# A change to a kernel

A Trainium2 kernel in raw Bass. Each change is traced through the code before it is run; then its result is given, and at the end why.

## The inputs

From the reference program:

~~~python
D_MODEL = 1024
BATCH = 1
SEQ = 256
DEPTH = 2
DEC_BATCH = 8
DEC_SEQ = 1
PAST_LEN = 256
PAGE_SIZE = 128
N_HEADS = 8
N_KV_HEADS = 2
HEAD_DIM = 64
GROUP = N_HEADS // N_KV_HEADS
Q_W = N_HEADS * HEAD_DIM
KV_W = N_KV_HEADS * HEAD_DIM
CMP_BLOCK = 32
CMP_STRIDE = 16
CMP_HIDDEN = 128
SEL_BLOCK = 64
N_SEL = 8
WINDOW = 512
Q_BLOCK = 128
ROPE_THETA = 10000.0
SSM_WIDTH = D_MODEL // 2
SSM_GROUP = 16
SSM_GROUPS = SSM_WIDTH // SSM_GROUP
SSM_STATE = 64
SSM_CHUNK = 128
D_FF = 11 * D_MODEL // 4
CONV_W = 3
PLE_DIM = 256
EPS = 1e-6
NEG_INF = -1e30
FORCE_SCORE = 1e9
SCALE = HEAD_DIM ** -0.5
SPLIT_SIZES = (Q_W, KV_W, KV_W, KV_W, KV_W, KV_W, KV_W, 3 * N_HEADS, SSM_WIDTH, D_MODEL, D_MODEL)
N_IN = sum(SPLIT_SIZES)
kernel_name = 'nsa_s5_hybrid_decode_step'
~~~

The reference program's inputs, by name, type and shape:

~~~text
x_prompt: float32 [1, 256, 1024]
x_sample: float32 [8, 1, 1024]
cache_cmp: float32 [2, 20, 128, 2, 2, 64]
cache_sel: float32 [2, 20, 128, 2, 2, 64]
cache_win: float32 [2, 8, 256, 2, 2, 64]
state_ssm_re: float32 [2, 8, 32, 64]
state_ssm_im: float32 [2, 8, 32, 64]
state_conv: float32 [2, 8, 2, 2816]
page_table: int32 [8, 2]
p_prompt: float32 [2, 1, 256, 256]
p_sample: float32 [2, 8, 1, 256]
g_attn: float32 [2, 1024]
w_in: float32 [2, 1024, 3864]
g_q: float32 [2, 64]
g_kc: float32 [2, 64]
g_ks: float32 [2, 64]
g_kw: float32 [2, 64]
cmp_wk1: float32 [2, 32, 64, 128]
cmp_pek: float32 [2, 32, 64]
cmp_wk2: float32 [2, 128, 64]
cmp_wv1: float32 [2, 32, 64, 128]
cmp_pev: float32 [2, 32, 64]
cmp_wv2: float32 [2, 128, 64]
ssm_a_re: float32 [2, 32, 64]
ssm_a_im: float32 [2, 32, 64]
ssm_log_dt: float32 [2, 32]
ssm_b_re: float32 [2, 32, 64, 16]
ssm_b_im: float32 [2, 32, 64, 16]
ssm_c_re: float32 [2, 32, 16, 64]
ssm_c_im: float32 [2, 32, 16, 64]
ssm_d: float32 [2, 32, 16]
w_a: float32 [2, 512, 1024]
w_glu1: float32 [2, 512, 1024]
w_glu2: float32 [2, 512, 1024]
w_o: float32 [2, 1024, 1024]
g_ffn: float32 [2, 1024]
w_up: float32 [2, 1024, 5632]
conv_w: float32 [2, 3, 2816]
conv_b: float32 [2, 2816]
w_down: float32 [2, 2816, 1024]
g_ple: float32 [2, 1024]
w_ple_gate: float32 [2, 1024, 1024]
w_ple: float32 [2, 256, 1024]
~~~

## The kernel

This version passes the check below. Parts that the changes do not touch are left out, as marked.

~~~python
from contextlib import ExitStack
import concourse.bass as bass
from concourse import mybir
F32 = mybir.dt.float32
I32 = mybir.dt.int32
ALU = mybir.AluOpType
ACT = mybir.ActivationFunctionType
AX = mybir.AxisListType.X
ds = bass.ds
P = 128
D, DEPTH, SEQ, NB = 1024, 2, 256, 8
NT = SEQ + NB
KD = D // P
H, KV, HD = 8, 2, 64
QW, KVW = H * HD, KV * HD
PAGE, PAGES = 128, 2
PAST = PAGE * PAGES
CB, CS, NCMP = 32, 16, (SEQ - 32) // 16 + 1
SSMW, GC, NG, NS_ = 512, 16, 32, 64
ST = NG * NS_ // P
FF = 2816
KF = FF // P
PLE = 256
QKV = QW + 6 * KVW + 3 * H
U0, GA0 = QKV, QKV + SSMW
EPS = 1e-6
SCALE = HD ** -0.5
NEG = -1e30
NSEQ = NB + 1
KEYS = 2 * (PAST + 1) + NCMP
NEW0, CMP0 = 2 * PAST, 2 * PAST + 2
XR = 2 * NSEQ + 1
INV2PI = 0.15915494309189535
CONSTS = 16
ROUND = 12582912.0
PI2_A, PI2_B, PI2_C = 6.28125, 0.0019350051879882812, 3.0199157663446332e-07
SLOT = 2240
SLOTS = 5
QW_CHUNKS = [(256 * i, 256) for i in range(4)] + [(1024, 280)]
GATES_AT = (5, 8, 11)
ACT_PRO, DVE_PRO = 4, 4
BANKS = 3
def offsets(stages):
    at, out = 0, {}
    for name, n in stages:
        out[name] = at
        at += n
    return out, at
A_AT, ACT_LAYER = offsets((
    ("u", 4), ("qkv", 3 * len(QW_CHUNKS) + 2 * NB + 2 * len(GATES_AT)), ("pe", 1), ("states", 1),
    ("gates_rotary", 4), ("turn_qk", 9), ("cmp", 1), ("hidden", 2),
    ("v_cmp", 3), ("gates_softmax", 2), ("s_probs", 1), ("p_probs", 2 * H + 4), ("glu", KD), ("conv", 1),
    ("up", KF), ("gate_rows", 6), ("ple_in", 2), ("ple", KD), ("ple_gate", KD)))
V_AT, DVE_LAYER = offsets((
    ("params", 1), ("norm0", 1), ("c", 2), ("b", 2), ("h0", 1), ("s_drive", 1),
    ("drive", ST), ("s_gates", 1), ("k_cmp", 1), ("s_scores", 2), ("c_scores", 2), ("p_scores", 2 * H), ("w_a", KD), ("glu", KD), ("w_o", KD),
    ("norm1", 1), ("up", KF), ("down", KD), ("norm2", 1)))
def act_jobs(L, stage, n=0):
    return L * ACT_LAYER + (ACT_PRO + A_AT[stage] + n)
def dve_jobs(L, stage, n=0):
    return L * DVE_LAYER + (DVE_PRO + V_AT[stage] + n)
def caches_turned(L, s):
    return act_jobs(L, "qkv", 4 * s + 4 + 2 * sum(j <= 2 * s for j in GATES_AT))
def probs_turned(L, u):
    return act_jobs(L, "p_probs", u + u // 4 + 2)
# ... lines 66 to 83 left out
V_LOADS = 16 * (NB * PAGES + 2)
CHUNKS = weight_chunks()
NCH = len(CHUNKS)
assert NCH % SLOTS == 0
def trunk(nc, A, C, O):
    ctx = ExitStack()
    with ctx:
        def sb(name, shape, dt=F32):
            return ctx.enter_context(nc.sbuf_tensor(name, shape, dt))
        def sem(name):
            return ctx.enter_context(nc.semaphore(name))
        ring = sb("ring", [P, SLOTS, SLOT])
        hT = sb("hT", [P, KD, NT])
        xn = sb("xn", [P, KD, NT])
        z = sb("z", [P, 3, QKV])
        vpast = sb("vpast", [P, 2, NB, PAGES, KVW])
        prompt_cmp = sb("prompt_cmp", [P, 4 * KVW])
        R1 = sb("R1", [P, KF * NT])
        kall = sb("kall", [P, NB * KEYS])
        sg = sb("sg", [P, 2, KD, NT])
        kT = sb("kT", [P, 2, SEQ])
        qpad = sb("qpad", [P, NB * 64 + 64])
        Sf = sb("Sf", [P, 6 * SEQ])
        PT = sb("PT", [P, 2, 2, 2, SEQ])
# ... lines 108 to 111 left out
        BT = sb("BT", [P, 2, 4, P])
        CT = sb("CT", [P, 2, 4, P])
# ... lines 114 to 139 left out
        GX = sb("GX", [P, 2, 2 + NT])
# ... lines 141 to 146 left out
        c_ccos = sb("c_ccos", [P, NCMP])
        c_csin = sb("c_csin", [P, NCMP])
        c_cmask = sb("c_cmask", [P, 2, 2, NCMP])
        c_ones = sb("c_ones", [P, P])
        c_gmask = sb("c_gmask", [P, 2])
        c_rmask = sb("c_rmask", [P, 2])
        c_qmask = sb("c_qmask", [P, 4])
        c_pow = sb("c_pow", [P, 8])
        c_sel = sb("c_sel", [NB, 64])
        c_diag = sb("c_diag", [64, NB])
        c_head = sb("c_head", [64, 8])
        c_bias = sb("c_bias", [P, 2])
        xrows = R1[:, 0:3 * D].rearrange("p (t d) -> p t d", t=3)
        XT = R1[:, 0:2 * XR * P].rearrange("p (v r t) -> p v r t", v=2, r=XR)
        vpf = vpast[:].rearrange("p b s g k -> p (b s g k)")
        rot = vpf[:, 0:2048].rearrange("p (b c i t) -> p b c i t", b=2, c=2, i=2)
        rotw = vpf[:, 2048:3072].rearrange("p (w x) -> p w x", w=2)
        rot0 = vpf[:, 3072:4096].rearrange("p (c i t) -> p c i t", c=2, i=ST)
        W1 = R1[:, 2 * XR * P:2 * XR * P + 512].rearrange("p (c t) -> p c t", c=2)
        W2 = Sf[:, 2 * SEQ:4 * SEQ].rearrange("p (c t) -> p c t", c=2)
        G = kT[:]
        HH = pcw[:].rearrange("p b x -> p (b x)").rearrange("p (b c t) -> p b c t", b=2, c=2)
# ... lines 169 to 182 left out
        def S(u):
            at, nk = (0, SEQ, 3 * SEQ, 4 * SEQ)[u % 4], P * (u % 2 + 1)
            return Sf[:, at:at + 2 * nk].rearrange("p (b k) -> p b k", b=2)
# ... lines 186 to 190 left out
        SS = R1[0:64, 3072:3072 + KEYS]
        PTs = R1[:, 3632:4080]
        SP_ = R1[:, 4080:4320].rearrange("p (h n) -> p h n", h=16)
# ... lines 194 to 202 left out
        bankA = [ctx.enter_context(nc.psum_tensor(f"bank_act{i}", [P, 512], F32)) for i in range(BANKS)]
        bankV = [ctx.enter_context(nc.psum_tensor(f"bank_dve{i}", [P, 512], F32)) for i in range(BANKS)]
        bankO = ctx.enter_context(nc.psum_tensor("bank_o", [P, 512], F32))
        bankY = ctx.enter_context(nc.psum_tensor("bank_y", [P, 512], F32))
# ... lines 207 to 210 left out
        act_ready, act_freed = sem("act_ready"), sem("act_freed")
# ... lines 212 to 234 left out
        zeroed = sem("zeroed")
# ... lines 236 to 253 left out
        def _(sp):
            def cols(name, k0, nk, c0, n):
                w = A[name].rearrange("l (k p) n -> p (l k) n", p=P)
                per = A[name].shape[1] // P
                return lambda L: w[:, ds(L * per + k0, nk), c0:c0 + n]
            def heads(name, c0, n, half):
                w = A[name].rearrange("l (g c d) n -> d (l g) c n", g=KV, c=4)
                return lambda L: w[:, ds(L * KV + half, 1), :, c0:c0 + n]
            with nc.allow_non_contiguous_dma(reason="short rows"):
                sp.dma_start(c_id[:], C["ident"]).then_inc(ident_in, 16)
                for t, name in ((c_ones, "ones"), (c_pow, "pow"), (c_bias, "bias"), (c_mask, "mask"), (c_cos, "cos"), (c_sin, "sin"),
                                (c_ccos, "ccos"), (c_csin, "csin"), (c_cmask, "cmask"),
                                (c_gmask, "gmask"), (c_rmask, "rmask"), (c_qmask, "qmask"), (c_sel, "sel"),
                                (c_diag, "diag"), (c_head, "head")):
                    sp.dma_start(t[:], C[name]).then_inc(consts_in, 16)
                sp.dma_start(pt_sb[:], A["page_table"].rearrange("s (a g) -> a (s g)", a=1)).then_inc(consts_in, 16)
            with sp.Fori(0, DEPTH) as L:
                for m, (name, i) in enumerate(CHUNKS):
                    slot = m % SLOTS
                    count = L * NCH + (m + 2)
                    if name in ("u", "qkv"):
                        count = sp.to_reg(count)
                        sp.wait_ge(ident_in, 16)
                    sp.wait_ge(weights_used, count)
                    def put(k, n, off, width, src, rows=slice(0, P)):
                        dst = ring[rows, slot, 0:k * width].rearrange("p (k n) -> p k n", k=k)
                        sp.dma_start(dst[:, :, off:off + n], src).then_inc(weights_in[slot], 16)
                    if name == "cmp":
                        w = A[("cmp_wk1", "cmp_wv1")[i]].rearrange("l (j a) d f -> (a d) (l j) f", a=2)
# ... lines 283 to 311 left out
        def dmas_of(name):
            return 2 if name in ("cmp", "w_a", "glu", "up") else 1
        slot_total = [sum(16 * dmas_of(n) for n, _ in CHUNKS[s::SLOTS]) for s in range(SLOTS)]
        def slot_count(m):
            return sum(16 * dmas_of(n) for n, _ in CHUNKS[m % SLOTS:m + 1:SLOTS])
        @block.gpsimd
        def _(pool):
            def await_(what, count):
                count = pool.to_reg(count)
                pool.wait_ge(consts_in, 16 * CONSTS)
                pool.wait_ge(what, count)
            with nc.allow_non_contiguous_dma(reason="short rows"):
                pool.dma_start(xrows[:, 0:2, :], A["x_prompt"].rearrange("b (t p) d -> p (b t) d", p=P)).then_inc(x_in, 16)
                pool.dma_start(xrows[0:NB, 2, :], A["x_sample"].rearrange("s a d -> s (a d)")).then_inc(x_in, 16)
                pool.memset(qpad[:], 0.0).then_inc(zeroed, 1)
                pool.memset(GX[:, :, 0:2], 0.0).then_inc(zeroed, 1)
                with pool.Fori(0, DEPTH) as L:
                    pool.sem_clear(pool_step)
                    step = [0]
                    def link(ins):
                        step[0] += 1
                        ins.then_inc(pool_step, 1)
                        pool.wait_ge(pool_step, step[0])
                    def load(dst, src, done):
                        pool.dma_start(dst, src).then_inc(done, 16)
                    def layer(name, how, **kw):
                        return A[name].rearrange(how, **kw)
# ... lines 339 to 357 left out
                    n_pool = A["cache_sel"].shape[1]
                    def turn(src, k, i, ni, n, outs):
                        cc, sn = (cs[:, j, k, i:i + ni].unsqueeze(1).unsqueeze(3).broadcast_to([P, 2, ni, n]) for j in range(2))
                        w0, w1 = (rotw[:, j, 0:2 * ni * n].rearrange("p (c i t) -> p c i t", c=2, i=ni) for j in range(2))
                        pool.tensor_tensor(w0, src, cc, ALU.mult)
                        link(pool.tensor_tensor(w1, src, sn, ALU.mult))
                        pool.tensor_tensor(outs[0], w0[:, 0], w1[:, 1], ALU.subtract)
                        return pool.tensor_tensor(outs[1], w0[:, 1], w1[:, 0], ALU.add)
                    def small_tables():
                        await_(trig_ready, L + 1)
                        pool.memset(rot0[:, 0, :, 0:1], 1.0)
                        link(pool.memset(rot0[:, 1, :, 0:1], 0.0))
                        for k in range(5):
                            n = 1 << k
                            link(turn(rot0[:, :, :, 0:n], k, 0, ST, n, [rot0[:, c, :, n:2 * n] for c in range(2)]))
                    def tables(q):
# ... lines 374 to 377 left out
                        T = rot[:, q % 2]
# ... lines 379 to 427 left out
                    for j, (outp, outs) in enumerate(((cmp_p, cmp_s), (sel_p, sel_s), (win_p, None))):
# ... lines 429 to 432 left out
                        if outs is not None:
                            pool.dma_start(outs.rearrange("l s a v g d -> (l s) (a v g d)")[ds(L * NB, NB), :],
                                           z[0:NB, 2, c0:c0 + 256]).then_inc(rows_out, 16)
                    pool.dma_start(win_s.rearrange("l s t v g d -> (l s) (t v g d)")[ds(L * NB, NB), (PAST - 1) * 256:PAST * 256],
                                   z[0:NB, 2, 1024:1280]).then_inc(rows_out, 16)
# ... lines 438 to 443 left out
                    load(p_rows[0:NB, 2, :], A["p_sample"].rearrange("l s a k -> (l s) (a k)")[ds(L * NB, NB), :], ple_in)
                    await_(act_freed, act_jobs(L, "gate_rows", 6))
                    pool.dma_start(conv_p.rearrange("l b j f -> (l b j) f")[ds(L * 2, 2), :], gp_rows[0:2, :]).then_inc(conv_out, 16)
                    pool.dma_start(conv_s.rearrange("l s j f -> (l s) j f")[ds(L * NB, NB), 1, :], gp_rows[2:10, :]).then_inc(conv_out, 16)
                    await_(conv_out, L * 32 + 32)
                    await_(states_out, L * 64 + 64)
                await_(act_freed, act_jobs(DEPTH, "u", 3))
                await_(dve_freed, dve_jobs(DEPTH, "params", 3))
                pool.dma_start(y_prompt.rearrange("b (t p) d -> p (b t) d", p=P), xrows[:, 0:2, :]).then_inc(y_out, 16)
# ... lines 453 to 460 left out
        def _(pe):
            def small():
                pe.wait_ge(consts_in, 16 * CONSTS)
            def run(L, program, base_a, base_v):
                n_a, n_v, chunk = [0], [0], [0]
                def act_bank(few_rows=False):
                    n = n_a[0]
                    n_a[0] += 1
                    if n >= BANKS or base_a is not None:
                        count = (base_a if base_a is not None else 0) + (n - BANKS + 1 if n >= BANKS else 0)
                        if few_rows:
                            count = pe.to_reg(count)
                            small()
                        pe.wait_ge(act_freed, count)
                    return bankA[n % BANKS]
                def dve_bank(few_rows=False):
                    n = n_v[0]
                    n_v[0] += 1
                    if n >= BANKS or base_v is not None:
                        count = (base_v if base_v is not None else 0) + (n - BANKS + 1 if n >= BANKS else 0)
                        if few_rows:
                            count = pe.to_reg(count)
                            small()
                        pe.wait_ge(dve_freed, count)
                    return bankV[n % BANKS]
                def next_chunk():
                    m = chunk[0]
                    chunk[0] += 1
                    pe.wait_ge(weights_in[m % SLOTS], L * slot_total[m % SLOTS] + slot_count(m))
                    fresh[0] = True
                    return ring[:, m % SLOTS, :]
                fresh = [False]
                def mm(out, lhsT, rhs, k, nk):
                    ins = pe.matmul(out, lhsT, rhs, start=(k == 0), stop=(k == nk - 1))
                    if fresh[0]:
                        assert k < nk - 1
                        ins.then_inc(weights_used, 1)
                        fresh[0] = False
                    return ins
                program(L, act_bank, dve_bank, next_chunk, mm)
                return n_a[0], n_v[0], chunk[0]
            def prologue(L, act_bank, dve_bank, next_chunk, mm):
                pe.wait_ge(ident_in, 16)
                pe.wait_ge(x_in, 32)
                for k in range(KD):
                    bank = act_bank() if k % 2 == 0 else dve_bank()
                    for t in range(2):
                        pe.transpose(bank[:, t * P:t * P + P], xrows[:, t, k * P:k * P + P], ident)
                    pe.transpose(bank[:, SEQ:NT], xrows[0:NB, 2, k * P:k * P + P], ident[0:NB, 0:NB]).then_inc(act_ready if k % 2 == 0 else dve_ready, 1)
            def layer(L, act_bank, dve_bank, next_chunk, mm):
                small()
                pe.wait_ge(params_in, L * 112 + 112)
                pe.wait_ge(dt_rows_ready, L + 1)
# ... lines 514 to 518 left out
                def cmp_rows(rows):
                    bank = act_bank()
                    for c in range(0, 4 * P, P):
                        last = pe.transpose(bank[:, c:c + P], rows[:, c:c + P], ident)
                    last.then_inc(act_ready, 1)
                def cache_rows(j):
                    s, what = divmod(j, 2)
                    if what == 0:
                        pe.wait_ge(k_in[s % 2], L * 2 * 16 * (NB // 2) + 2 * 16 * (s // 2 + 1))
                        pe.wait_ge(kw_in[s % 2], L * 16 * (NB // 2) + 16 * (s // 2 + 1))
                        bank = act_bank()
                        for b in range(2):
                            for g in range(PAGES):
                                c = (2 * b + g) * P
                                last = pe.transpose(bank[:, c:c + P], kst[:, s % 2, b, g, :], ident)
                        last.then_inc(act_ready, 1)
                    else:
                        pe.wait_ge(cmp_in[s % 2], L * 4 * 16 * (NB // 2) + 4 * 16 * (s // 2 + 1))
                        cmp_rows(cst[:, s % 2, :])
                def sum_squares(n):
                    bank = dve_bank()
                    if n == 0:
                        for k in range(KD):
                            pe.wait_ge(squared, L * 3 * KD + k + 1)
                            last = mm(bank[:, 0:NT], c_ones[:], xn[:, k, :], k, KD)
                    else:
                        pe.wait_ge(added, L * 2 + n)
                        last = pe.matmul(bank[:, 0:NT], c_ones[:], xn[:, KD - 1, :], start=True, stop=True)
                    last.then_inc(dve_ready, 1)
                sum_squares(0)
                def normed_to(n, k):
                    pe.wait_ge(normed, L * 3 * KD + (n * KD + k + 1))
                def columns(width, tiles, rhs, nk, claim, ready, norm=None):
                    w = next_chunk()[:, 0:nk * width].rearrange("p (k n) -> p k n", k=nk)
                    for j in range(tiles):
                        bank = claim()
                        for k in range(nk):
                            if norm is not None and j == 0:
                                normed_to(norm, k)
                            last = mm(bank[:, 0:NT], w[:, k, P * j:P * j + P], rhs[:, k, :], k, nk)
                        last.then_inc(ready, 1)
# ... lines 560 to 586 left out
                def drive(i):
                    a, k = 32 * (i % 4), i // 4
                    bank = dve_bank()
                    for r in range(2):
                        last = pe.matmul(bank[:, SEQ * r:SEQ * r + SEQ], BT[a:a + 32, r, k, :], uT[a:a + 32, k, 0:SEQ],
                                         start=True, stop=True)
                    last.then_inc(dve_ready, 1)
                def outputs(i):
                    a, k = 32 * (i % 4), i // 4
                    pe.wait_ge(state_ready, L * ST + i + 1)
                    if i % 4 == 0:
                        pe.wait_ge(y_taken, L * 4 + k + 1)
                    o = bankY[a:a + 32, :]
                    for r in range(2):
                        pe.matmul(o[:, 0:SEQ], CT[:, r, k, a:a + 32], HH[:, i % 2, r, :], start=(r == 0), stop=(r == 1))
                    for r in range(2):
                        last = pe.matmul(o[:, SEQ:NT], CT[:, r, k, a:a + 32], hs[:, r, i:i + ST * (NB - 1) + 1:ST],
                                         start=(r == 0), stop=(r == 1))
                    last.then_inc(y_ready, 1)
                drive(0)
                gate_tile = [0]
                def gates(tiles):
                    for _ in range(tiles):
                        i = gate_tile[0]
                        gate_tile[0] += 1
                        if i % 2 == 0:
                            gate_w[0] = next_chunk()[:, 0:KD * 256].rearrange("p (k n) -> p k n", k=KD)
                        bank = act_bank()
                        for k in range(KD):
                            last = mm(bank[:, 0:NT], gate_w[0][:, k, P * (i % 2):P * (i % 2) + P], xn[:, k, :], k, KD)
                        last.then_inc(act_ready, 1)
                gate_w = [None]
                jobs = 0
                for c0, n in QW_CHUNKS:
                    w = next_chunk()[:, 0:KD * n].rearrange("p (k n) -> p k n", k=KD)
                    for t in range(3):
                        m = P if t < 2 else NB
                        bank = act_bank()
                        for k in range(KD):
                            last = mm(bank[0:m, 0:n], xn[:, k, P * t:P * t + m], w[:, k, :], k, KD)
                        last.then_inc(act_ready, 1)
                        cache_rows(jobs)
                        drive(jobs + 1)
                        outputs(jobs)
                        if jobs in GATES_AT:
                            gates(2)
                        jobs += 1
                cache_rows(jobs)
                outputs(jobs)
                small()
                pe.wait_ge(pe_in, L * 32 + 32)
                bank = act_bank(few_rows=True)
                for v in range(2):
                    last = pe.transpose(bank[:, 16 * v:16 * v + 16], pe_rows[:, v, :], ident[0:16, 0:16])
                last.then_inc(act_ready, 1)
                pe.wait_ge(state_ready, L * ST + ST)
                bank = act_bank()
                for r in range(2):
                    pe.transpose(bank[:, P * r:P * r + P], hs[:, r, :], ident)
                for r in range(2):
                    last = pe.transpose(bank[0:ST, 256 + P * r:256 + P * r + P], hfin[:, r, :], ident)
                last.then_inc(act_ready, 1)
                gates(4)
                for t in range(3):
# ... lines 651 to 657 left out
                    if t < 2:
                        last.then_inc(act_ready, 1)
                        small()
                        bank = act_bank(few_rows=True)
                    off = 0 if t < 2 else 4 * NB
                    for j, c0 in enumerate((768, 1024)):
                        last = pe.transpose(bank[:, off + m * j:off + m * j + m], z[0:m, t, c0:c0 + KVW], eye)
                    last.then_inc(act_ready, 1)
                    if t < 2:
                        gates(2)
                bank = dve_bank()
                pe.wait_ge(gates_ready, L + 1)
                pe.matmul(bank[0:64, 0:24], c_sel[:], bg[0:NB, 2, :], start=True, stop=True).then_inc(dve_ready, 1)
                pe.wait_ge(rows_back, L * 32 + 32)
                cmp_rows(prompt_cmp[:])
                pe.wait_ge(act_freed, act_jobs(L, "hidden"))
                for v in range(2):
                    w = next_chunk()[:, 0:16 * P].rearrange("p (j f) -> p j f", j=16)
                    bank = act_bank()
                    for j in range(16):
                        last = mm(bank[:, 0:XR * NCMP], w[:, j, :], XT[:, v, :, j:j + 8 * NCMP - 7:8], j, 16)
                    last.then_inc(act_ready, 1)
                pe.wait_ge(act_freed, act_jobs(L, "hidden", 1))
                bank = dve_bank()
                pe.wait_ge(more_in, L * 128 + 128)
# ... lines 683 to 687 left out
                last.then_inc(dve_ready, 1)
                pe.wait_ge(act_freed, act_jobs(L, "hidden", 2))
                for j in range(3):
                    bank = act_bank()
                    for i in range(3):
                        for g in range(KV):
                            c = (g * NSEQ + 3 * j + i) * NCMP
                            last = pe.matmul(bank[0:NCMP, (2 * i + g) * HD:(2 * i + g + 1) * HD], hg[:, 1, c:c + NCMP], w2[:, 2, :],
                                             start=True, stop=True)
                    last.then_inc(act_ready, 1)
                pe.wait_ge(kcmp_ready, L + 1)
                pe.wait_ge(act_freed, act_jobs(L, "v_cmp", 3))
                for c0, n in ((0, 2 * PAST), (NEW0, KEYS - NEW0)):
                    bank = dve_bank()
# ... lines 702 to 711 left out
                def head_scores(u):
                    idx, t = divmod(u, 2)
                    c, g = divmod(idx, 2)
                    bank = dve_bank()
                    n = P * (t + 1)
                    pe.matmul(bank[:, 0:2 * n], qT[64 * g:64 * g + 64, c, P * t:P * t + P], kT[64 * g:64 * g + 64, :, 0:n],
                              start=True, stop=True).then_inc(dve_ready, 1)
# ... lines 719 to 747 left out
                def turn_cmp(c):
                    bank = act_bank()
                    for g in range(KV):
                        for t in range(2):
                            last = pe.transpose(bank[0:NCMP, (2 * g + t) * P:(2 * g + t + 1) * P], SP_[:, 8 * t + 4 * g + c, :], ident)
                    last.then_inc(act_ready, 1)
                def turn_probs(u):
                    t = u % 2
                    pe.wait_ge(p_prob, L * 16 + u + 1)
                    bank = act_bank()
                    for b in range(2):
                        for k in range(t + 1):
                            c = ((t + 1) * b + k) * P
                            last = pe.transpose(bank[:, c:c + P], S(u)[:, b, P * k:P * k + P], ident)
                    last.then_inc(act_ready, 1)
# ... lines 763 to 811 left out
                for f in range(KF):
                    w = next_chunk()[:, 0:KD * 256].rearrange("p (k n) -> p k n", k=KD)
                    for half, claim, ready in ((0, act_bank, act_ready), (1, dve_bank, dve_ready)):
# ... lines 815 to 819 left out
                        last.then_inc(ready, 1)
                pe.wait_ge(act_freed, act_jobs(L, "up", KF))
                for j in range(6):
                    bank = act_bank()
                    for f in range(4 * j, min(4 * j + 4, KF)):
                        last = pe.transpose(bank[0:10, P * (f - 4 * j):P * (f - 4 * j) + P], gcol[:, f, :], ident)
                    last.then_inc(act_ready, 1)
                for o in range(KD):
                    bank = dve_bank()
                    for half in range(2):
                        w = next_chunk()[:, 0:11 * P].rearrange("p (k n) -> p k n", k=11)
                        for k in range(11):
                            kk = 11 * half + k
                            pe.wait_ge(dve_freed, dve_jobs(L, "up", kk + 1)) if o == 0 else None
                            last = mm(bank[:, 0:NT], w[:, k, :], act[:, kk, :], kk, KF)
                    last.then_inc(dve_ready, 1)
                pe.wait_ge(ple_in, L * 32 + 32)
                for k in range(2):
                    small()
                    bank = act_bank(few_rows=True)
                    for t in range(2):
                        pe.transpose(bank[:, P * t:P * t + P], p_rows[:, t, P * k:P * k + P], ident)
                    pe.transpose(bank[:, SEQ:NT], p_rows[0:NB, 2, P * k:P * k + P], ident[0:NB, 0:NB]).then_inc(act_ready, 1)
                pe.wait_ge(act_freed, act_jobs(L, "ple_in", 2))
                sum_squares(2)
                columns(D, KD, pT, 2, act_bank, act_ready)
                for i in range(4):
                    columns(256, 2, xn, KD, act_bank, act_ready, 2 if i == 0 else None)
            def epilogue(L, act_bank, dve_bank, next_chunk, mm):
                pe.wait_ge(h_done, DEPTH * KD + KD)
                for t in range(3):
                    m = P if t < 2 else NB
                    for j in range(2):
                        bank = act_bank() if j == 0 else dve_bank()
                        for k in range(4):
                            last = pe.transpose(bank[0:m, P * k:P * k + P], hT[:, 4 * j + k, P * t:P * t + m], ident)
                        last.then_inc(act_ready if j == 0 else dve_ready, 1)
            pe.sem_inc(weights_used, SLOTS)
            assert run(0, prologue, None, None)[0:2] == (ACT_PRO, DVE_PRO)
# ... lines 859 to 863 left out
        def _(act_):
            n = [0]
            def fn(out, in_, func=ACT.Copy, **kw):
                return act_.activation(out, in_, func, **kw)
            def take(base):
                act_.wait_ge(act_ready, base + (n[0] + 1))
                n[0] += 1
                return bankA[(n[0] - 1) % BANKS]
            act_.sem_inc(o_taken, 1)
            for k in range(0, KD, 2):
                fn(hT[:, k, :], take(0)[:, 0:NT]).then_inc(act_freed, 1)
            def squares(L, i, done, at, tiles=range(KD)):
                for k in tiles:
                    act_.wait_ge(done, at(k))
                    fn(xn[:, k, :], hT[:, k, :], ACT.Square).then_inc(squared, 1)
            def std(L, i):
                fn(warm[:], c_bias[:, 1:2], ACT.Sqrt)
                act_.wait_ge(dve_ready, dve_jobs(L, f"norm{i}", 1))
                fn(rstd[:], bankV[V_AT[f"norm{i}"] % BANKS][:, 0:NT], ACT.Sqrt, scale=1.0 / D, bias=c_bias[:, 0:1]).then_inc(std_ready, 1)
            act_.wait_ge(consts_in, 16 * CONSTS)
            act_.wait_ge(zeroed, 2)
            with act_.Fori(0, DEPTH) as L:
                n[0] = 0
                base = L * ACT_LAYER + ACT_PRO
                squares(L, 0, h_done, lambda k: L * KD + (k + 1))
                with nc.allow_non_contiguous_dma(reason="short rows"):
                    act_.dma_start(bst[:, 0], A["ssm_b_re"].rearrange("l (i g) s c -> (g s) (l i) c", g=2)[:, ds(L * ST, ST), :]).then_inc(smat_in, 16)
                    act_.dma_start(bst[:, 1], A["ssm_b_im"].rearrange("l (i g) s c -> (g s) (l i) c", g=2)[:, ds(L * ST, ST), :]).then_inc(smat_in, 16)
                    act_.dma_start(cst_c[:, 0], A["ssm_c_re"].rearrange("l (k g) c s -> (g c) (l k) s", g=8)[:, ds(L * 4, 4), :]).then_inc(smat_in, 16)
                    act_.dma_start(cst_c[:, 1], A["ssm_c_im"].rearrange("l (k g) c s -> (g c) (l k) s", g=8)[:, ds(L * 4, 4), :]).then_inc(smat_in, 16)
# ... lines 894 to 900 left out
                def cache_rows(j):
                    s, what = divmod(j, 2)
                    bank = take(base)
                    if what == 0:
                        fn(keys[:, s, 0:2 * PAST], bank[:]).then_inc(act_freed, 1)
                        if s + 2 < NB:
                            window_keys(s + 2)
                    else:
                        fn(XT[:, :, 0:2 * NSEQ, :].rearrange("p v (g s) t -> p v g s t", g=KV)[:, :, :, s, :],
                           bank[:].rearrange("p (v g t) -> p v g t", v=2, g=KV)).then_inc(act_freed, 1)
                win = A["cache_win"].rearrange("l s (b t) v g d -> t (l s) b v (g d)", b=PAGES)
                def window_keys(s):
                    act_.dma_start(kst[:, s % 2, 1, :, :], win[:, ds(L * NB + s, 1), :, 0, :]
                                   .rearrange("t a b k -> t (a b) k")).then_inc(kw_in[s % 2], 16)
# ... lines 915 to 917 left out
                def gates(tiles):
                    for _ in range(tiles):
                        i = gate_tile[0]
                        gate_tile[0] += 1
                        fn(sg[:, i // KD, i % KD, :], take(base)[:, 0:NT], ACT.Tanh, scale=0.5).then_inc(act_freed, 1)
                for i in range(4):
                    fn(uT[:, i, :], take(base)[:, 0:NT]).then_inc(act_freed, 1)
                jobs = 0
                for c0, w in QW_CHUNKS:
                    for t in range(3):
                        m = P if t < 2 else NB
                        dst, src = z[0:m, t, c0:c0 + w], take(base)[0:m, 0:w]
                        if c0 < QW:
                            dst = z[0:m, t, 0:QW].rearrange("p (c g d) -> p c g d", c=4, g=KV)[:, :, c0 // 256, :]
                            src = src.rearrange("p (c d) -> p c d", c=4)
                        fn(dst, src).then_inc(act_freed, 1)
                        cache_rows(jobs)
                        if jobs in GATES_AT:
                            gates(2)
                        jobs += 1
                cache_rows(jobs)
                bank = take(base)
                for v in range(2):
                    last = fn(XT[:, v, 2 * NSEQ, :].rearrange("p (r j) -> p r j", j=16),
                              bank[:, 16 * v:16 * v + 16].unsqueeze(1).broadcast_to([P, 8, 16]))
                last.then_inc(act_freed, 1)
                act_.wait_ge(act_freed, act_jobs(L, "pe", 1))
                fn(bg[:, 0:2, :], z[:, 0:2, 1280:QKV], ACT.Tanh, scale=0.5)
                fn(bg[0:NB, 2, :], z[0:NB, 2, 1280:QKV], ACT.Tanh, scale=0.5).then_inc(gates_tanh, 1)
                bank = take(base)
                fn(st_out[:], bank[:, 0:2 * P].rearrange("p (r n) -> p r n", r=2))
# ... lines 949 to 963 left out
                fn(XT[:, :, 0:2 * NSEQ, :].rearrange("p v (g s) t -> p v g s t", g=KV)[:, :, :, NB, :],
                   take(base)[:].rearrange("p (v g t) -> p v g t", v=2, g=KV)).then_inc(act_freed, 1)
                for k in range(4):
                    act_.wait_ge(y_taken, L * 4 + k + 2)
# ... lines 968 to 985 left out
                def exps(u):
                    act_.wait_ge(p_max, L * 2 * H + u + 1)
                    for b in range(2):
                        last = fn(S(u)[:, b], S(u)[:, b], ACT.Exp, bias=mx[:, u % 4, b:b + 1],
                                  accum_out=sums[:, u % 4, b:b + 1])
                    last.then_inc(p_exp, 1)
# ... lines 992 to 1023 left out
                def gelu(f):
                    act_.wait_ge(conved, L * KF + f + 1)
                    if f >= 2:
                        act_.wait_ge(dve_freed, dve_jobs(L, "up", f - 1))
                    fn(tg[:, f % 2, :], cv[:, f % 2, :], ACT.Gelu_apprx_tanh).then_inc(ff_gelu, 1)
# ... lines 1029 to 1057 left out
        def _(dve):
            n, step = [0], [0]
            def take(base):
                dve.wait_ge(dve_ready, base + (n[0] + 1))
                n[0] += 1
                return bankV[(n[0] - 1) % BANKS]
            def link(ins):
                step[0] += 1
                ins.then_inc(dve_step, 1)
                dve.wait_ge(dve_step, step[0])
            tt, ts, stt = dve.tensor_tensor, dve.tensor_scalar, dve.scalar_tensor_tensor
            MUL, ADD, SUB, MAX, MIN = ALU.mult, ALU.add, ALU.subtract, ALU.max, ALU.min
# ... lines 1070 to 1076 left out
            with dve.Fori(0, DEPTH) as L:
# ... lines 1078 to 1080 left out
                def add_squares(i, k):
                    if k >= 1:
                        dve.wait_ge(squared, L * 3 * KD + (i * KD + k + 1))
                        ins = tt(xn[:, k, :], xn[:, k - 1, :], xn[:, k, :], ADD)
                        if k < KD - 1:
                            link(ins)
                        else:
                            ins.then_inc(added, 1)
                def norm(i):
                    take(base)
                    dve.wait_ge(std_ready, L * 3 + i + 1)
                    dve.reciprocal(rstd[:], rstd[:]).then_inc(dve_freed, 1)
                    dve.wait_ge(dve_freed, base + n[0])
                    for k in range(KD):
                        stt(xn[:, k, :], hT[:, k, :], prm[:, KD * i + k:KD * i + k + 1], rstd[:], MUL, MUL).then_inc(normed, 1)
# ... lines 1096 to 1155 left out
                def over(x):
                    return x.unsqueeze(1).broadcast_to([P, NB, ST])
                def rows(x):
                    return x.rearrange("p (s i) -> p s i", s=NB)
# ... lines 1160 to 1201 left out
                def parts(t):
                    m = P if t < 2 else NB
                    return m, z[0:m, t, 0:QW].rearrange("p (h d) -> p h d", h=H), \
                        z[0:m, t, QW:1280].rearrange("p (j v g d) -> p j v g d", j=3, v=2, g=KV)[:, :, 0]
# ... lines 1206 to 1270 left out
                def scores(u):
                    t = u % 2
                    nk = P * (t + 1)
                    bank = take(base)
                    if u >= 4:
                        dve.wait_ge(act_ready, probs_turned(L, u - 4))
                    stt(S(u), bank[:, 0:2 * nk].rearrange("p (b k) -> p b k", b=2), SCALE,
                        c_mask[:, SEQ - nk:SEQ].unsqueeze(1).broadcast_to([P, 2, nk]), MUL, ADD).then_inc(dve_freed, 1)
                    dve.wait_ge(dve_freed, base + n[0])
                    dve.tensor_reduce(mx[:, u % 4, 0:2], S(u), AX, MAX, negate=True).then_inc(p_max, 1)
                def weigh(u):
                    idx, t = divmod(u, 2)
                    c, g = divmod(idx, 2)
                    h = 4 * g + c
                    nk = P * (t + 1)
                    dve.wait_ge(p_exp, L * 2 * H + u + 1)
                    f = sums[:, u % 4, 2:4]
                    link(dve.reciprocal(f, sums[:, u % 4, 0:2]))
                    link(tt(f, f, bg[:, t, 3 * h + 1:3 * h + 3], MUL))
                    tt(S(u), S(u), f.unsqueeze(2).broadcast_to([P, 2, nk]), MUL).then_inc(p_prob, 1)
# ... lines 1291 to 1333 left out
                norm(1)
                dve.wait_ge(act_freed, act_jobs(L, "conv", 1))
                def conv(f):
                    dve.wait_ge(gate_copied, L * KF + f + 1)
                    if f >= 2:
                        dve.wait_ge(ff_gelu, L * KF + f - 1)
                    x, c = GX[:, f % 2, :], cv[:, f % 2, :]
                    tap = [cvT[:, f, 16 + j:17 + j] for j in range(4)]
                    old = cvT[:, f, 0:16].rearrange("p (s j) -> p s j", j=2)
                    link(ts(c, x[:, 2:2 + NT], tap[2], tap[3], MUL, ADD))
                    stt(c[:, 0:SEQ], x[:, 1:1 + SEQ], tap[1], c[:, 0:SEQ], MUL, ADD)
                    link(stt(c[:, SEQ:NT], old[:, :, 1], tap[1], c[:, SEQ:NT], MUL, ADD))
                    stt(c[:, 0:SEQ], x[:, 0:SEQ], tap[0], c[:, 0:SEQ], MUL, ADD)
                    stt(c[:, SEQ:NT], old[:, :, 0], tap[0], c[:, SEQ:NT], MUL, ADD).then_inc(conved, 1)
                def gated(f):
                    bank = take(base)
                    dve.wait_ge(ff_gelu, L * KF + f + 1)
                    tt(act[:, f, :], tg[:, f % 2, :], bank[:, 0:NT], MUL).then_inc(dve_freed, 1)
# ... lines 1352 to 1361 left out
                for o in range(KD):
                    dve.wait_ge(act_freed, act_jobs(L, "ple_gate", o + 1))
                    link(stt(cv[:, o % 2, :], tg[:, o % 2, :], 1.0, plT[:, o, :], ADD, MUL))
                    stt(hT[:, o, :], cv[:, o % 2, :], 0.5, hT[:, o, :], MUL, ADD).then_inc(h_done, 1)
# ... lines 1366 to 1370 left out
def constants():
# ... lines 1372 to 1375 left out
    def rot(pos):
        ang = pos.astype(f)[:, None] * inv[None, :]
        co, si = np.cos(ang).astype(f), np.sin(ang).astype(f)
        return np.concatenate([co, co], 1), np.concatenate([-si, si], 1)
# ... lines 1380 to 1387 left out
    c = {
        "ident": np.eye(P), "mask": mask,
        "cos": co.reshape(3, P, HD).transpose(1, 0, 2), "sin": si.reshape(3, P, HD).transpose(1, 0, 2),
        "ccos": np.concatenate([cend.T, cend.T]), "csin": np.concatenate([send.T, send.T]),
        "cmask": np.stack([np.where(seen, 0, NEG), seen], 1),
        "ones": np.ones((P, P)),
        "gmask": np.stack([np.arange(P) < 64, np.arange(P) >= 64], 1),
        "rmask": np.stack([np.arange(P) // 16 % 2 == 0, np.arange(P) // 16 % 2 == 1], 1),
        "qmask": np.arange(P)[:, None] // 32 == np.arange(4)[None, :],
        "pow": np.tile(2.0 ** np.arange(8), (P, 1)),
        "sel": np.arange(NB)[:, None] == row[None, :] // 8,
        "diag": row[:, None] // 8 == np.arange(NB)[None, :],
        "head": row[:, None] % 8 == np.arange(8)[None, :],
        "bias": np.tile(np.array([EPS, np.pi / 2]), (P, 1)),
    }
    return {k: np.ascontiguousarray(v.astype(f)) for k, v in c.items()}
OUT_SHAPES = [(1, SEQ, D), (NB, 1, D)] + [(DEPTH, 1, SEQ, 2, KV, HD)] * 3 + [(DEPTH, 1, NG, NS_)] * 2 + \
    [(DEPTH, 1, 2, FF)] + [(DEPTH, NB, 1, 2, KV, HD)] * 2 + [(DEPTH, NB, PAST, 2, KV, HD)] + \
    [(DEPTH, NB, NG, NS_)] * 2 + [(DEPTH, NB, 2, FF)]
def kernel(**inputs):
    import numpy as np
# ... lines 1409 to 1412 left out
    for name, value in inputs.items():
        a = np.ascontiguousarray(value)
        arrays[f"in_{name}_dram"] = a
        A[name] = nc.dram_tensor(f"in_{name}_dram", a.shape, mybir.dt.from_np(a.dtype), kind="ExternalInput").ap()
    for name, a in constants().items():
        arrays[f"c_{name}_dram"] = a
        C[name] = nc.dram_tensor(f"c_{name}_dram", a.shape, F32, kind="ExternalInput").ap()
    for i, shape in enumerate(OUT_SHAPES):
        O.append(nc.dram_tensor(f"out_{i}_dram", shape, F32, kind="ExternalOutput").ap())
# ... lines 1422 to 1425 left out
~~~

## The check

Each version is built for the chip and then run in the instruction-level simulator with its race detector on. The run must end, and the outputs must be finite and agree with the reference within bounds. A version can fail by a data race, a semaphore race, a deadlock, NaN or inf, wrong values, a read of memory that it has not written, or a refusal by the build. The simulator fills memory that was never written with NaN and refuses most reads of bytes that still belong to an earlier tile.

## Change 1, to the kernel above

~~~diff
--- before.py
+++ after.py
@@ -31,7 +31,7 @@
 NEW0, CMP0 = 2 * PAST, 2 * PAST + 2
 XR = 2 * NSEQ + 1
 INV2PI = 0.15915494309189535
-CONSTS = 16
+CONSTS = 17
 ROUND = 12582912.0
 PI2_A, PI2_B, PI2_C = 6.28125, 0.0019350051879882812, 3.0199157663446332e-07
 SLOT = 2240
@@ -47,7 +47,7 @@
         at += n
     return out, at
 A_AT, ACT_LAYER = offsets((
-    ("u", 4), ("qkv", 3 * len(QW_CHUNKS) + 2 * NB + 2 * len(GATES_AT)), ("pe", 1), ("states", 1),
+    ("u", 4), ("qkv", 3 * len(QW_CHUNKS) + 2 * NB + 2 * len(GATES_AT)), ("samples", 3), ("pe", 1), ("states", 1),
     ("gates_rotary", 4), ("turn_qk", 9), ("cmp", 1), ("hidden", 2),
     ("v_cmp", 3), ("gates_softmax", 2), ("s_probs", 1), ("p_probs", 2 * H + 4), ("glu", KD), ("conv", 1),
     ("up", KF), ("gate_rows", 6), ("ple_in", 2), ("ple", KD), ("ple_gate", KD)))
@@ -94,7 +94,7 @@
             return ctx.enter_context(nc.semaphore(name))
         ring = sb("ring", [P, SLOTS, SLOT])
         hT = sb("hT", [P, KD, NT])
-        xn = sb("xn", [P, KD, NT])
+        xn_all = sb("xn", [P, KD * NT + 24])
         z = sb("z", [P, 3, QKV])
         vpast = sb("vpast", [P, 2, NB, PAGES, KVW])
         prompt_cmp = sb("prompt_cmp", [P, 4 * KVW])
@@ -153,9 +153,11 @@
         c_qmask = sb("c_qmask", [P, 4])
         c_pow = sb("c_pow", [P, 8])
         c_sel = sb("c_sel", [NB, 64])
+        c_quad = sb("c_quad", [P, NB])
         c_diag = sb("c_diag", [64, NB])
         c_head = sb("c_head", [64, 8])
         c_bias = sb("c_bias", [P, 2])
+        xn = xn_all[:, 0:KD * NT].rearrange("p (k t) -> p k t", k=KD)
         xrows = R1[:, 0:3 * D].rearrange("p (t d) -> p t d", t=3)
         XT = R1[:, 0:2 * XR * P].rearrange("p (v r t) -> p v r t", v=2, r=XR)
         vpf = vpast[:].rearrange("p b s g k -> p (b s g k)")
@@ -263,7 +265,7 @@
                 sp.dma_start(c_id[:], C["ident"]).then_inc(ident_in, 16)
                 for t, name in ((c_ones, "ones"), (c_pow, "pow"), (c_bias, "bias"), (c_mask, "mask"), (c_cos, "cos"), (c_sin, "sin"),
                                 (c_ccos, "ccos"), (c_csin, "csin"), (c_cmask, "cmask"),
-                                (c_gmask, "gmask"), (c_rmask, "rmask"), (c_qmask, "qmask"), (c_sel, "sel"),
+                                (c_gmask, "gmask"), (c_rmask, "rmask"), (c_qmask, "qmask"), (c_sel, "sel"), (c_quad, "quad"),
                                 (c_diag, "diag"), (c_head, "head")):
                     sp.dma_start(t[:], C[name]).then_inc(consts_in, 16)
                 sp.dma_start(pt_sb[:], A["page_table"].rearrange("s (a g) -> a (s g)", a=1)).then_inc(consts_in, 16)
@@ -620,10 +622,13 @@
                 for c0, n in QW_CHUNKS:
                     w = next_chunk()[:, 0:KD * n].rearrange("p (k n) -> p k n", k=KD)
                     for t in range(3):
-                        m = P if t < 2 else NB
                         bank = act_bank()
                         for k in range(KD):
-                            last = mm(bank[0:m, 0:n], xn[:, k, P * t:P * t + m], w[:, k, :], k, KD)
+                            if t < 2:
+                                last = mm(bank[:, 0:n], xn[:, k, P * t:P * t + P], w[:, k, :], k, KD)
+                            else:
+                                q, at = 32 * (k % 4), k * NT + SEQ
+                                last = pe.matmul(bank[q:q + 32, 0:n], xn_all[:, at:at + 32], w[:, k, :], start=(k < 4), stop=(k >= 4))
                         last.then_inc(act_ready, 1)
                         cache_rows(jobs)
                         drive(jobs + 1)
@@ -633,6 +638,11 @@
                         jobs += 1
                 cache_rows(jobs)
                 outputs(jobs)
+                pe.wait_ge(act_freed, act_jobs(L, "samples"))
+                for c0 in range(0, QKV, 512):
+                    n = min(512, QKV - c0)
+                    bank = act_bank()
+                    pe.matmul(bank[0:NB, 0:n], c_quad[:], z[:, 2, c0:c0 + n], start=True, stop=True).then_inc(act_ready, 1)
                 small()
                 pe.wait_ge(pe_in, L * 32 + 32)
                 bank = act_bank(few_rows=True)
@@ -925,10 +935,9 @@
                 jobs = 0
                 for c0, w in QW_CHUNKS:
                     for t in range(3):
-                        m = P if t < 2 else NB
-                        dst, src = z[0:m, t, c0:c0 + w], take(base)[0:m, 0:w]
+                        dst, src = z[:, t, c0:c0 + w], take(base)[:, 0:w]
                         if c0 < QW:
-                            dst = z[0:m, t, 0:QW].rearrange("p (c g d) -> p c g d", c=4, g=KV)[:, :, c0 // 256, :]
+                            dst = z[:, t, 0:QW].rearrange("p (c g d) -> p c g d", c=4, g=KV)[:, :, c0 // 256, :]
                             src = src.rearrange("p (c d) -> p c d", c=4)
                         fn(dst, src).then_inc(act_freed, 1)
                         cache_rows(jobs)
@@ -936,6 +945,9 @@
                             gates(2)
                         jobs += 1
                 cache_rows(jobs)
+                for c0 in range(0, QKV, 512):
+                    n_ = min(512, QKV - c0)
+                    fn(z[0:NB, 2, c0:c0 + n_], take(base)[0:NB, 0:n_]).then_inc(act_freed, 1)
                 bank = take(base)
                 for v in range(2):
                     last = fn(XT[:, v, 2 * NSEQ, :].rearrange("p (r j) -> p r j", j=16),
@@ -1396,6 +1408,7 @@
         "qmask": np.arange(P)[:, None] // 32 == np.arange(4)[None, :],
         "pow": np.tile(2.0 ** np.arange(8), (P, 1)),
         "sel": np.arange(NB)[:, None] == row[None, :] // 8,
+        "quad": np.arange(P)[:, None] % 32 == np.arange(NB)[None, :],
         "diag": row[:, None] // 8 == np.arange(NB)[None, :],
         "head": row[:, None] % 8 == np.arange(8)[None, :],
         "bias": np.tile(np.array([EPS, np.pi / 2]), (P, 1)),
~~~

### Trace

1. The diff, in order.
   - `CONSTS` goes from 16 to 17.
   - A stage `("samples", 3)` goes between "qkv" and "pe" in the ACT job table.
   - `xn` becomes a view of `xn_all`, `[P, KD * NT + 24]`.
   - New tensor `c_quad` `[P, NB]`; `xn` is the first KD*NT columns, reshaped.
   - `c_quad` joins the sp constant loads.
   - PE, t == 2: eight matmuls into four 32-partition quadrants of one `bankA`, stationary `xn_all[:, at:at+32]`.
   - PE: a wait on "samples", then three matmuls with `c_quad` over `z[:, 2, ...]`.
   - ACT: the qkv copies take all 128 partitions for every t; three more copies go back into `z[0:NB, 2, ...]`.
   - `constants()` gains "quad".

2. Constant count. The loop tuple had 15 entries (ones, pow, bias, mask, cos, sin, ccos, csin, cmask, gmask, rmask, qmask, sel, diag, head) and the page table made 16. With quad it is 17, equal to `CONSTS`. PE reads `c_quad` after the `small()` that opens `layer`, whose wait is `16 * CONSTS` = 272, so all loads have landed. The array is [128, 8] and matches the tensor.

3. Job counts. QKV = 512 + 6*128 + 24 = 1304, so `range(0, QKV, 512)` gives 0, 512 and 1024 with n = 512, 512, 280: three jobs on PE and three on ACT, as the table says. "qkv" holds 12 + 16 + 6 = 34. Bank turns follow the running count on both sides, so the shift by 3 keeps them aligned. `caches_turned` starts from "qkv", which does not move. `probs_turned` uses the table and moves with it.

4. Could the new PE wait hang? `pe.wait_ge(act_freed, act_jobs(L, "samples"))` asks for base + 4 + 34. ACT reaches that after its last `cache_rows(jobs)`, whose bank PE filled just before the wait. ACT needs nothing later from PE to get there. The increments come from the copies themselves. No cycle on these lines.

5. Weight release. `next_chunk` sets `fresh[0]`; at t = 0, k = 0, `mm` posts `weights_used` and clears it. The t = 2 matmuls bypass `mm`, and no release is due there. The ring chunk being released at its first matmul is the scheme of the printed `mm`; the count per chunk is unchanged.

6. PSUM groups. For k = 0..3 the outputs are partitions 0, 32, 64, 96 with `start=True`; for k = 4..7 they repeat with `start=False`. Does one start clear a neighbour's bits? The Trainium skill's PSUM page gives a zero region of bank times the quadrants written, so the four groups are independent. Each output of 32 columns at a multiple of 32 is a legal column tile, and all use the same row span of 128, so the warning about different row tiles does not apply. Together they write all 128 partitions, so the ACT read `take(base)[:, 0:w]` sees no unwritten PSUM.

7. What the quadrants hold. The stationary operand has 32 columns from `at = k * NT + SEQ`, of which only 8 are sample columns. k = 0: 256..287, so 264..287 are prompt columns 0..23 of tile 1. k = 3: 1048..1079, of which 1056..1079 belong to tile 4. These extra columns are finite normalized data, already required by the t = 0 matmuls. They yield junk rows 8..31 of each quadrant, which `c_quad` multiplies by 0, since p % 32 == s selects only rows s, 32+s, 64+s, 96+s.

8. Last trip, k = 7: `at` = 7*264 + 256 = 2104, end 2136. `KD * NT` = 2112. Who writes 2112..2135 of `xn_all`? The added name occurs in the allocation, in the `xn` view that stops at 2112, and in this matmul. Unchanged lines, the unseen ones included, predate the name `xn_all` and go through the view `xn`, whose norm and square writes end at tile 7. The memsets added to `zeroed` are `qpad` and `GX`. The diff adds no memset. The 24 columns are therefore never written, and the simulator holds NaN in them.

9. Following the NaN. With q = 32 * (7 % 4) = 96, stationary columns 8..31 land on partitions 104..127 of the bank. Each output there is a sum over 128 rows of NaN times a weight, so it is NaN, accumulated onto the k = 3 result. It happens at the first qkv chunk of layer 0, in every column 0..255, and again in the other chunks. ACT then executes `dst, src = z[:, t, c0:c0 + w], take(base)[:, 0:w]` for t = 2 and puts NaN in `z[104:128, 2, ...]`.

10. Does the selection hide it? The second matmul contracts all 128 partitions: `pe.matmul(bank[0:NB, 0:n], c_quad[:], z[:, 2, c0:c0 + n], ...)`. Partition 104 has 104 % 32 = 8, a zero row of `c_quad`, but 0 times NaN is NaN. All eight sample rows become NaN in all 1304 columns, and `fn(z[0:NB, 2, ...])` stores them. From there the DMA of `z[0:NB, 2, c0:c0 + 256]` carries them to the sample cache outputs. Nothing masks them.

11. Remaining places. The column permutation for c0 < 512 fills all 512 query columns on every partition before the "samples" wait, and the sum over partitions is taken column by column, so the permuted layout survives. ACT overwrites `z[0:NB, 2, c0:...]` only after the matmul that read those columns signals `act_ready`; later matmuls read other columns. The fp32 copies and the 512-column bank limit are legal. Growth is 96 + 32 bytes per partition, small. Waits of Pool and DVE on sample rows of `z` are in left-out lines and are not guessed at.

12. Weighing. The one certain fault is the unwritten tail of `xn_all`, met on every schedule at k = 7 of the first t == 2 job. Semaphore counts, bank turns and quadrant groups close. The read is in bounds of its own tensor and no earlier tile owns it, so the forecast is that it appears as NaN in the matmul result and the sample outputs; a report naming the never-written read is the nearest alternative.

Verdict before the run: it produces NaN or inf (chance of passing: 4 in 100).

### Result

The version read memory that it had not written, or went out of bounds.

~~~text
RuntimeError: Attempt to read data for sbuf tensor xn (id: 8) accessed memory that's partially uninitialized
~~~

## Trying a fix

Step 8 found it: the message's `xn` is the buffer held as `xn_all`, and at k = 7 columns 2112 to 2135 have no writer. A repair can put finite values there before PE reads; ACT can do so, ahead of its first `squared` increment, without another semaphore.

~~~diff
--- before.py
+++ after.py
@@ -893,4 +893,5 @@
             act_.wait_ge(consts_in, 16 * CONSTS)
             act_.wait_ge(zeroed, 2)
+            fn(xn_all[:, KD * NT:KD * NT + 24], c_ones[:, 0:24])
             with act_.Fori(0, DEPTH) as L:
                 n[0] = 0
~~~

The copy follows the wait on `consts_in` and precedes every `squared` increment for which PE waits in `sum_squares(0)`. It writes exactly the 24 missing columns, and the view `xn` stops before them, so both layers read finite ones that `c_quad` discards. No count or space changes. The remaining risk is a hidden fault: left-out readers of sample rows of `z` may still wait on the end of "qkv", before the three restoring copies, or left-out views may use rows 8 to 127. Chance of passing: 72 in 100.

The patched version passed the check.

The run confirms that the 24 columns were the only obstacle the check met; the patched version was not run on a chip. The patch cures the fault: the bytes are written before PE reads them, through waits already there. It costs one small ACT copy, gives up no part of the change, and the printed lines show no other place to mend. The feared early reads of `z` did not show in the check; their waits stand in left-out lines, so only the run speaks for them.

## Why change 1 failed

The rule comes from the stated check: a matmul's read of operand bytes never written is refused, whatever a later multiplication by zero would do with them. Before the change the t == 2 slice was `xn[:, k, P * t:P * t + m]` with m = NB, so it took 8 sample columns and stayed inside the written tile.

On a chip the surplus products land in rows 104 to 127, which `c_quad` multiplies by 0. Finite leftovers vanish; a NaN or inf would spoil all sample rows.

The trace in hindsight. The fault was forecast rightly but the kind of outcome was not: NaN in the outputs was forecast, a refused read came.

Step 8 decided it, and it holds.

Step 12 is false in "the forecast is that it appears as NaN in the matmul result and the sample outputs": the simulator stopped at the read. It had named the never-written read as "the nearest alternative". Steps 9 and 10 followed values past that stop, so no run tested their path.

Step 3 is false in ""qkv" holds 12 + 16 + 6 = 34": `QW_CHUNKS` has five chunks, four of 256 columns and one of 280, so the stage holds 15 + 16 + 6 = 37 jobs. Step 4 repeats the slip: the wait asks for base + 4 + 37. The code computes both sides from the table, so the shift by 3 and the absence of a cycle stand.

Step 5 is false in "The ring chunk being released at its first matmul". The load of chunk m waits for `m + 2` in layer 0, and `weights_used` starts at `SLOTS`, which is 5, so the load needs the first matmuls of chunks 0 to m - 4. The earlier chunk in its slot is m - 5, which is thus released by the first matmul of the chunk after it. The t == 2 matmuls of a chunk come before that release, so the change is still safe there.

Step 11 left unseen Pool and DVE waits open; the patched version keeps that code and passed in the simulator.

To carry over. When a matmul operand is widened to a full 32-column quadrant over a padded buffer, compute the last trip's end index and find the write of the padding and the wait that orders it. Zero rows in a later selection matrix do not excuse the unwritten read.
